# A change to a kernel

A Trainium2 kernel in raw Bass. Each change is traced through the code before it is run; then its result is given, and at the end why.

## The inputs

From the reference program:

~~~python
D_MODEL = 2048
BATCH = 1
SEQ = 256
DEPTH = 1
CHUNK = 64
Q_BLOCK = 128
ATTN_WIDTH = D_MODEL // 2
SSM_WIDTH = D_MODEL - ATTN_WIDTH
N_HEADS = 8
HEAD_DIM = ATTN_WIDTH // (2 * N_HEADS)
V_DIM = 2 * HEAD_DIM
ROT_DIM = HEAD_DIM // 4
ROPE_THETA = 500000.0
SSM_GROUP = 16
N_SSM_GROUPS = SSM_WIDTH // SSM_GROUP
SSM_STATE = 64
D_FF = 256 * ((8 * D_MODEL // 3 + 255) // 256)
IN_COLS = 3 * ATTN_WIDTH + SSM_WIDTH
N_MOD = 9
EPS = 1e-6
NEG_INF = -1e30
kernel_name = "hymba_diffattn_s5_macaron_block"
~~~

The reference program's inputs, by name, type and shape:

~~~text
x: float32 [1, 256, 2048]
c: float32 [1, 2048]
positions: int32 [1, 256]
w_ada: float32 [1, 2048, 18432]
b_ada: float32 [1, 18432]
ffn1_norm: float32 [1, 2048]
ffn1_w1: float32 [1, 2048, 5632]
ffn1_w3: float32 [1, 2048, 5632]
ffn1_w2: float32 [1, 5632, 2048]
mix_norm: float32 [1, 2048]
w_in: float32 [1, 2048, 4096]
q_norm: float32 [1, 64]
k_norm: float32 [1, 64]
lambda_q1: float32 [1, 64]
lambda_k1: float32 [1, 64]
lambda_q2: float32 [1, 64]
lambda_k2: float32 [1, 64]
attn_subln: float32 [1, 128]
ssm_a_re: float32 [1, 64, 64]
ssm_a_im: float32 [1, 64, 64]
ssm_log_dt: float32 [1, 64]
ssm_b_re: float32 [1, 64, 64, 16]
ssm_b_im: float32 [1, 64, 64, 16]
ssm_c_re: float32 [1, 64, 16, 64]
ssm_c_im: float32 [1, 64, 16, 64]
ssm_d: float32 [1, 64, 16]
w_glu: float32 [1, 1024, 1024]
b_glu: float32 [1, 1024]
ssm_out_norm: float32 [1, 1024]
w_out: float32 [1, 2048, 2048]
ffn2_norm: float32 [1, 2048]
ffn2_w1: float32 [1, 2048, 5632]
ffn2_w3: float32 [1, 2048, 5632]
ffn2_w2: float32 [1, 5632, 2048]
~~~

## The kernel

This version passes the check below. Parts that the changes do not touch are left out, as marked.

~~~python
from contextlib import ExitStack
import numpy as np
import concourse.bass as bass
from concourse import mybir
F32 = mybir.dt.float32
F32R = mybir.dt.float32r
I32 = mybir.dt.int32
ACT = mybir.ActivationFunctionType
ALU = mybir.AluOpType
AX = mybir.AxisListType
P = 128
D = 2048
T = 256
TT = T // P
KD = D // P
NB = 512
F = 5632
THIRDS = (4, 4, 3)
AW = 1024
SW = 1024
HEADS = 8
HD = 64
ROT = 16
GROUPS = 64
GC = 16
ST = 64
NT = GROUPS * ST // P
# ... lines 28 to 33 stand in the diff
TWO_PI = 2.0 * np.pi
C1 = 6.28125
C2 = float(np.float32(np.floor((TWO_PI - C1) * 2 ** 21) / 2 ** 21))
C3 = float(np.float32(TWO_PI - C1 - C2))
INV_FREQ = [float(v) for v in (np.float32(500000.0) ** (-np.arange(0, 16, 2, dtype=np.float32) / np.float32(16)))]
SIN_SCALE = float(np.nextafter(np.float32(TWO_PI), np.float32(0)))
FFN_QUADS = sum(8 * n + 4 * n for n in THIRDS)
Q_FFN1 = 0
Q_WIN = FFN_QUADS
Q_GLU = Q_WIN + 32
Q_OUT = Q_GLU + 4
Q_FFN2 = Q_OUT + 16
FFN_PAIRS = sum(n + 2 for n in THIRDS)
# ... lines 47 to 51 left out
T_H1 = 0
T_FFN1 = 8
T_H2 = T_FFN1 + 2 * sum(THIRDS)
T_U = T_H2 + 8
# ... lines 56 to 61 left out
T_AO = T_A2 + 2 * HEADS - A_FIRST
T_H3 = T_AO + 4
T_FFN2 = T_H3 + 8
# ... lines 65 to 75 left out
def build(nc, x, c, positions, w_ada, b_ada, ffn1_norm, ffn1_w1, ffn1_w3, ffn1_w2,
# ... lines 77 to 81 left out
    with ctx:
        def sb(name, shape, dt=F32):
            return ctx.enter_context(nc.sbuf_tensor(name, [P] + shape, dt))
        def overlay(first, *specs):
            with ExitStack() as s:
                if first:
                    s.enter_context(nc.sbuf_tensor(f"skip_{specs[0][0]}", [P, first // 4], F32))
                return [s.enter_context(nc.sbuf_tensor(n, [P] + shape, dt)) for n, shape, dt in specs]
        def sem(name):
            return ctx.enter_context(nc.semaphore(name))
        X = sb("X", [TT, D])
        raw = sb("raw", [4, 4, NB])
# ... lines 94 to 108 left out
        cond = sb("cond", [KD])
# ... lines 110 to 161 left out
        sm, pr, aw, at = overlay(
            24 * K, ("sm", [2, 2, T], F32), ("pr", [2, 2, T], F32), ("aw", [2, T], F32), ("at", [2, T], F32))
        (o_sq,) = overlay(58 * K, ("o_sq", [2, P], F32))
        def ps(name, n):
            return ctx.enter_context(nc.psum_tensor(name, [P, n, NB], F32))
        acc_a = ps("acc_a", 2)
        acc_b = ps("acc_b", 2)
        tr = ps("tr", 2)
        misc = ps("misc", 2)
        pairs = [acc_a, acc_b]
        raw_landed = [sem(f"raw_landed{i}") for i in range(4)]
        ada_landed = [sem(f"ada_landed{i}") for i in range(2)]
        rounded = sem("rounded")
# ... lines 175 to 180 stand in the diff
        tr_written = sem("tr_written")
        tr_hi = sem("tr_hi")
        tr_free = sem("tr_free")
        gate_diag = sem("gate_diag")
        gate_bcast = sem("gate_bcast")
        gate_saved = sem("gate_saved")
        x_added = sem("x_added")
        small_in = sem("small_in")
        x_in = sem("x_in")
        out_done = sem("out_done")
        const_ready = sem("const_ready")
        cols_t = sem("cols_t")
# ... lines 193 to 202 left out
        cond_r = sem("cond_ready")
# ... lines 204 to 253 left out
        def cols512(v, k, n):
            return v[:, 4 * k:4 * k + 4, bass.ds(n * NB, NB)]
        def thirds(q0, j0, t0):
            blk = 0
            for n in THIRDS:
                yield blk, n, q0, q0 + 8 * n, j0, t0
                blk, q0, j0, t0 = blk + n, q0 + 12 * n, j0 + n + 2, t0 + 2 * n
# ... lines 261 to 268 left out
        def ada_up(layer, t, s, i):
            if layer == 1 and t == 0:
                return ADA_UP1[0] + s // 4, 2 * i, s % 4, s // 4, False
            if s < 4 and (layer == 1 or t == 0):
                return (ADA_UP1[t], i, s, 1, True) if layer == 1 else (ADA_UP2, i, s, 0, not isinstance(i, int))
# ... lines 274 to 278 left out
        def ada_done_up(layer, t, s, i):
            if layer == 1 and t == 0:
                if s == 4:
                    return [(ADA_UP1[0], 2 * i, 0)]
                if s == 0 and not isinstance(i, int):
                    return [(ADA_UP1[0] - 1, 2 * i, 1)]
            elif s == 4 and layer == 1:
                return [(ADA_UP1[t], i, 1)]
            elif s == 4 and t == 0:
                return [(ADA_UP2, i, 0)]
            return []
        def ada_done_down(layer, t, s):
            if layer == 1 and t == 0 and s == 0:
                return [(ADA_UP1[0] + 2 * THIRDS[0] - 1, 0, 1)]
            if layer == 1 and s in (4, 8, min(12, 4 * THIRDS[t] - 1)):
# ... lines 294 to 299 stand in the diff
            return small[:, 96 + 8 * (i % 2):104 + 8 * (i % 2)]
        def tile_steps(s):
            if s < FIRST_STEP:
                return []
            return range((s - FIRST_STEP) * NT // (32 - FIRST_STEP), (s + 1 - FIRST_STEP) * NT // (32 - FIRST_STEP))
        block = ctx.enter_context(nc.Block())
        @block.sync
        def _(sp):
# ... lines 308 to 324 stand in the diff
            col(c.rearrange("a (k p) -> (a k) p", p=P), 0, 16, 1)
            col(ssm_a_re[0].rearrange("(r g) p -> r (g p)", g=2), 0, 32, 0)
            col(ssm_a_im[0].rearrange("(r g) p -> r (g p)", g=2), 32, 32, 0)
            sp.dma_start(small[64:96, 24:26], ssm_log_dt[0].rearrange("(r g) -> r g", g=2)).then_inc(small_in, 16)
            col(ffn1_norm.rearrange("a (k p) -> (a k) p", p=P), 16, 16, 1)
            col(mix_norm.rearrange("a (k p) -> (a k) p", p=P), 32, 16, 1)
            col(ffn2_norm.rearrange("a (k p) -> (a k) p", p=P), 48, 16, 1)
            col(ssm_out_norm.rearrange("a (k p) -> (a k) p", p=P), 64, 8, 1)
            col(attn_subln, 72, 1, 1)
            ba = b_ada.rearrange("a (k p) -> (a k) p", p=P)
            col(ba[0:128], 0, 128, 2)
            col(ba[128:144], 0, 16, 3)
            for dst, src in ((bnat_re, ssm_b_re), (bnat_im, ssm_b_im)):
                bv = src[0].rearrange("(r g) p c -> (g p) r c", g=2)
                sp.dma_start(dst[:], bv).then_inc(small_in, 16)
            for dst, src in ((cnat_re, ssm_c_re), (cnat_im, ssm_c_im)):
                cv = src[0].rearrange("(j g) c p -> (g c) j p", g=8)
                for h in range(2):
                    sp.dma_start(dst[:, :, 64 * h:64 * h + 64], cv).then_inc(small_in, 16)
            sp.dma_start(X[:], x_v).then_inc(x_in, 16)
            looped(sp, ADA_FIRST, load_first_ada)
# ... lines 346 to 353 stand in the diff
                            if a:
                                load_ada(*a[:3])
                    looped(sp, n, up)
                    for s in range(4 * n):
                        load_quad(qd + s, 0, cols512(w2[:, 4 * blk:4 * (blk + n)], s % n, s // n))
                        a = ada_down(layer, t, s)
                        if a:
                            load_ada(*a[:3])
            ffn(1, Q_FFN1, J_FFN1, T_FFN1, w1a, w3a, w2a)
            for s in range(32):
                load_quad(Q_WIN + s, 0, cols512(win_v, s % 4, WIN_JOBS[s // 4]))
                if s == 4:
                    sp.wait_ge(tr_free, T_H2 + 8)
                    sp.dma_start(dskip[:], ssm_d.rearrange("a g c -> a (g c)").to_broadcast([P, SW]))\
                        .then_inc(mix_in, 16)
                    sp.dma_start(qkn[:, 0], q_norm.to_broadcast([P, HD])).then_inc(mix2_in, 16)
                    sp.dma_start(qkn[:, 1], k_norm.to_broadcast([P, HD])).then_inc(mix2_in, 16)
                    sp.wait_ge(gain_ones, 1)
                    for w, gain in enumerate((q_norm, k_norm)):
                        for p0 in (ROT, HD + ROT):
                            sp.dma_start(gain_col[p0:p0 + HD - ROT, w:w + 1],
                                         gain[:, ROT:HD].rearrange("a d -> d a")).then_inc(mix2_in, 16)
                    for i, v in enumerate((lambda_q1, lambda_k1, lambda_q2, lambda_k2)):
                        sp.dma_start(lamv[:, i], v.to_broadcast([P, HD])).then_inc(mix2_in, 16)
                    sp.dma_start(posi[:], positions.rearrange("a (t p) -> p (a t)", p=P),
                                 allow_slow_non_contiguous=True).then_inc(mix2_in, 16)
                    sp.dma_start(posr[:], positions.to_broadcast([P, T])).then_inc(mix2_in, 16)
            for s in range(4):
                load_quad(Q_GLU + s, 0, cols512(glu_v, s % 2, s // 2))
            sp.wait_ge(ysum_ready, 2)
            sp.dma_start(bglu_b[:], b_glu.to_broadcast([P, SW])).then_inc(mix2_in, 16)
            for s in range(16):
                load_quad(Q_OUT + s, 0, cols512(wout_v, 2 * (1 - s // 8) + s % 2, s // 2 % 4))
            ffn(2, Q_FFN2, J_FFN2, T_FFN2, w1b, w3b, w2b)
            for n in range(4):
                sp.wait_ge(x_added, XA_FFN2 + 16 + 2 * n + 2)
                sp.dma_start(out_v[:, :, n * NB:(n + 1) * NB], X[:, :, n * NB:(n + 1) * NB]).then_inc(out_done, 16)
            sp.wait_ge(out_done, 64)
        @block.scalar
        def _(act):
            def round_quad(q, di):
                act.wait_ge(raw_landed[q % 4], 16 * (ADA_FIRST + q // 4 + 1) + 4 * di)
                if q >= 2 or not isinstance(di, int):
                    act.wait_ge(quads_used, q - 1 + di)
                nc.scalar.activation(w_hi[:, q % 2], raw[:, q % 4], ACT.Copy).then_inc(rounded, 1)
            def save_mod(b, db):
                act.wait_ge(cols_reduced, b + db + 1)
                nc.scalar.activation(mod[:, bass.ds(4 * b + 4 * db, 4)], misc[:, 0, 0:4], ACT.Copy).then_inc(mod_saved, 1)
            def h_norm(base, x_ready_n):
                if x_ready_n:
                    act.wait_ge(x_added, x_ready_n)
                else:
                    act.wait_ge(x_in, 16)
                for t in range(TT):
                    nc.scalar.activation(xs[:, t], X[:, t], ACT.Square, accum_out=ssq[:, t:t + 1]).then_inc(ssum, 1)
            def hi_scaled(bank, m, hi, k0, scale, bias):
                act.wait_ge(tr_written, bank + 1)
                for kk in range(2):
                    k = 2 * m + kk
                    last = nc.scalar.activation(hi[:, k0 + k], tr[:, bank % 2, kk * T:(kk + 1) * T], ACT.Identity,
                                                bias=bias(k), scale=scale(k))
                last.then_inc(tr_hi, 1)
# ... lines 416 to 425 stand in the diff
                                     tr[:, b], ACT.Copy).then_inc(tr_hi, 1)
            def save_gate(gg, n):
                act.wait_ge(gate_bcast, gg + 1)
                nc.scalar.activation(gate[:, n * NB:(n + 1) * NB], misc[:, 1], ACT.Copy).then_inc(gate_saved, 1)
            def ffn(layer, q0, j0, t0):
                for t, (blk, n, qu, qd, jp, tb) in enumerate(thirds(q0, j0, t0)):
                    def silu(i):
                        act.wait_ge(quads_used, qu + 4 + 8 * i)
                        if jp or not isinstance(i, int):
                            act.wait_ge(job_read[1], jp + i)
                        nc.scalar.activation(s1[:], acc_a[:], ACT.Silu).then_inc(job_read[0], 1)
# ... lines 437 to 443 stand in the diff
                                    hi_gt((tb, 2 * i - 2), i - 1, b)
                            if s == 5:
                                silu(i)
                            for b, db, _ in ada_done_up(layer, t, s - 1, i):
                                save_mod(b, db)
                    looped(act, n, up)
                    for s in range(4 * n):
                        round_quad(qd + s, 0)
                        if s == 2:
                            for b in range(2):
                                hi_gt((tb, 2 * n - 2), n - 1, b)
                        for b, db, _ in ada_done_down(layer, t, s - 1):
                            save_mod(b, db)
                        if t == 0 and s % n == 1:
                            save_gate((0, 8)[layer - 1] + s // n, s // n)
                    for b, db, _ in ada_done_down(layer, t, 4 * n - 1):
                        save_mod(b, db)
            def save_proj(j):
                act.wait_ge(quads_used, Q_WIN + 4 * j + 4)
# ... lines 463 to 467 left out
            for i, (c0, n) in enumerate(((0, 96), (96, 73), (C_BADA, 128), (C_BADA + 128, 16))):
                act.wait_ge(cols_t, i + 1)
                nc.scalar.activation(cols[:, c0:c0 + n], tr[:, i % 2, 0:n], ACT.Copy).then_inc(cols_saved, 1)
                if i == 1:
                    act.wait_ge(cols_saved, 2)
                    nc.scalar.activation(cond[:], cols[:, C_COND:C_COND + 16], ACT.Silu).then_inc(cond_r, 1)
# ... lines 474 to 478 left out
            act.wait_ge(dve_c, SSM_NF)
            nc.scalar.activation(sc[:, 5], sc[:, 4], ACT.Abs).then_inc(act_c, 1)
            nc.scalar.activation(sc[:, 6], sc[:, 4], ACT.Sin, scale=-SIN_SCALE).then_inc(act_c, 1)
            act.wait_ge(act_c, 3)
            nc.scalar.activation(sc[:, 7], sc[:, 5], ACT.Sin, scale=-SIN_SCALE, bias=half_pi[:, 0:1])\
                .then_inc(act_c, 1)
            save_mod(1, 0)
            save_mod(2, 0)
            for i in range(8):
                act.wait_ge(cols_t, 4 + i + 1)
                dst = (bt_re, bt_im)[i // 4][:, 2 * (i % 4):2 * (i % 4) + 2].rearrange("p a b -> p (a b)")
                nc.scalar.activation(dst, tr[:, i % 2, 0:256], ACT.Copy).then_inc(cols_saved, 1)
# ... lines 491 to 504 stand in the diff
                ins.then_inc(act_c, 1)
            def phase_parts(r):
                kp, xx, yy = parts[r % 2]
                if r >= 2:
                    act.wait_ge(nf_ready, r - 1)
                step(nc.scalar.activation(kp[:], iota_t[:], ACT.Identity, scale=psi[:, r:r + 1], bias=magic[:, 0:1]))
                nc.scalar.activation(xx[:], iota_t[:], ACT.Copy, scale=psi_hi[:, r:r + 1])
                nc.scalar.activation(yy[:], iota_t[:], ACT.Copy, scale=psi_lo[:, r:r + 1])
                act.wait_ge(act_c, steps[0])
                nc.scalar.activation(kp[:], kp[:], ACT.Identity, bias=magic[:, 1:2]).then_inc(parts_ready, 1)
            def angles():
                act.wait_ge(ang_ready, 1)
# ... lines 517 to 525 left out
                if r:
                    act.wait_ge(cs_ready, r)
                if r == 3:
                    act.wait_ge(u_scaled, 1)
                if r >= 4:
                    act.wait_ge(prods, r - 3)
                step(nc.scalar.activation(ab[:], nf[:, r % 2], ACT.Abs))
                nc.scalar.activation(cs[r % 4][:, 1], nf[:, r % 2], ACT.Sin, scale=-SIN_SCALE)
                act.wait_ge(act_c, steps[0])
                nc.scalar.activation(cs[r % 4][:, 0], ab[:], ACT.Sin, scale=-SIN_SCALE, bias=half_pi[:, 0:1])\
                    .then_inc(cs_ready, 1)
            def gelu(hf):
                act.wait_ge(ysum_ready, hf + 1)
# ... lines 539 to 545 stand in the diff
                if s == 9:
                    for m in range(4):
                        copy_bank(T_U + m, ut[:, 2 * m:2 * m + 2].rearrange("p k t -> p (k t)"))
                if s == 0:
                    phase_parts(0)
                    phase_parts(1)
                if s == 1 or s == 2:
                    cos_sin(s - 1)
                    phase_parts(s + 1)
                if s == 7:
                    angles()
                for r in tile_steps(s - 1):
                    if r + 2 < NT:
# ... lines 559 to 563 left out
            round_quad(Q_GLU + 1, 0)
# ... lines 565 to 580 left out
            round_quad(Q_GLU + 2, 0)
            save_gate(4, 0)
            round_quad(Q_GLU + 3, 0)
            sigmoid(0)
            round_quad(Q_OUT, 0)
# ... lines 586 to 593 left out
            round_quad(Q_OUT + 1, 0)
            sigmoid(1)
            def exps(i):
                act.wait_ge(mx_ready, i + 1)
                st = stat(i)
                for cc in range(2):
                    last = nc.scalar.activation(pr[:, i % 2, cc], sm[:, i % 2, cc], ACT.Exp, bias=st[:, cc:cc + 1],
                                                accum_out=st[:, 2 + cc:3 + cc])
                last.then_inc(p_ready, 1)
# ... lines 603 to 629 left out
            for s in range(8):
# ... lines 631 to 633 left out
                if s:
                    round_quad(Q_OUT + s + 1, 0)
                if steps:
                    attend(steps[1])
                if attention_steps(s) and attention_steps(s)[-1] == 2 * HEADS - 1:
                    output(2 * HEADS - 1)
            for m in range(4):
                bank = T_AO + m
                act.wait_ge(tr_written, bank + 1)
                nc.scalar.activation(h_hi[:, 2 * m:2 * m + 2].rearrange("p k t -> p (k t)"), tr[:, bank % 2], ACT.Copy,
                                     scale=small[:, 16:17]).then_inc(tr_hi, 1)
            for s in range(9, 16):
                round_quad(Q_OUT + s, 0)
# ... lines 647 to 653 stand in the diff
            chain = [0]
            rms = [0]
            added = [0]
            v = nc.vector
            def link(ins):
                chain[0] += 1
                ins.then_inc(dve_c, 1)
                dve.wait_ge(dve_c, chain[0])
            def split_quad(q, di):
                dve.wait_ge(rounded, q + 1 + di)
                if q >= 2 or not isinstance(di, int):
                    dve.wait_ge(quads_used, q - 1 + di)
                v.tensor_tensor(w_lo[:, q % 2], raw[:, q % 4], w_hi[:, q % 2].bitcast(F32), ALU.subtract)\
                    .then_inc(split, 1)
            def ada_quad(b, db, k, buf, strict=False):
                if b < ADA_FIRST:
                    src = raw[:, k]
                    dve.wait_ge(raw_landed[k], 16 * (b + 1))
# ... lines 672 to 686 stand in the diff
                dve.wait_ge(mod_saved, 12 * sub + 8)
                s0 = 48 * sub
                v.tensor_tensor(h_shift[:], mod[:, s0:s0 + 16], cols[:, C_BADA + s0:C_BADA + s0 + 16], ALU.add)
                link(v.tensor_tensor(gate_col[:], mod[:, s0 + 16:s0 + 32],
                                     cols[:, C_BADA + s0 + 16:C_BADA + s0 + 32], ALU.add))
                v.scalar_tensor_tensor(h_scale[:], gate_col[:], 1.0, cols[:, norm_c:norm_c + 16], ALU.add, ALU.mult)\
                    .then_inc(coef, 1)
                dve.wait_ge(coef, sub + 1)
            def inv_rms(ins):
                ins.then_inc(rms_in, 1)
                rms[0] += 1
                dve.wait_ge(rms_out, rms[0])
            def h_norm(ss0, dst, src):
                for t in range(TT):
                    rms[0] += 1
                    dve.wait_ge(rms_out, rms[0])
                    v.tensor_scalar(dst[:, t], src[:, t], rstd[:, t:t + 1], None, ALU.mult).then_inc(xs_ready, 1)
            def lo_scaled(bank, m, hi, lo, k0, scale, bias, tmp):
                dve.wait_ge(tr_hi, hi_count(bank) + 1)
                for kk in range(2):
                    k = 2 * m + kk
                    ins = v.tensor_scalar(tmp[:, m % 2, kk * T:(kk + 1) * T], tr[:, bank % 2, kk * T:(kk + 1) * T],
                                          scale(k), bias(k), ALU.mult, ALU.add)
                link(ins)
                v.tensor_tensor(lo[:, k0 + 2 * m:k0 + 2 * m + 2].rearrange("p k t -> p (k t)"), tmp[:, m % 2],
                                hi[:, k0 + 2 * m:k0 + 2 * m + 2].rearrange("p k t -> p (k t)").bitcast(F32),
                                ALU.subtract).then_inc(tr_free, 1)
# ... lines 714 to 723 stand in the diff
                v.tensor_tensor(gt_lo[:, dst].rearrange("p k t -> p (k t)"), tr[:, b],
                                gt_hi[:, dst].rearrange("p k t -> p (k t)").bitcast(F32), ALU.subtract)\
                    .then_inc(tr_free, 1)
            def add_x(pair, pi, job_quads, n, gsem):
                dve.wait_ge(quads_used, job_quads)
                if gsem is not None:
                    dve.wait_ge(gate_saved, gsem)
                if added[0]:
                    dve.wait_ge(x_added, added[0])
                added[0] += TT
                for t in range(TT):
                    ins = v.tensor_tensor(g[:, t], pairs[pair][:, t], gate[:, n * NB:(n + 1) * NB], ALU.mult)
# ... lines 736 to 740 left out
            def gate_column(sub, factor):
                dve.wait_ge(mod_saved, 12 * sub + 12)
                s0 = 48 * sub + 32
                link(v.tensor_tensor(gate_col[:], mod[:, s0:s0 + 16], cols[:, C_BADA + s0:C_BADA + s0 + 16], ALU.add))
                v.tensor_scalar(gate_col[:], gate_col[:], factor, None, ALU.mult).then_inc(gate_cols, 1)
            def ffn(layer, q0, j0, t0):
                for t, (blk, n, qu, qd, jp, tb) in enumerate(thirds(q0, j0, t0)):
                    def hidden(i, m):
                        dve.wait_ge(quads_used, qu + 8 + 8 * m)
                        dve.wait_ge(job_read[0], jp + m + 1)
                        dve.wait_ge(tr_written, tb + 2 * m)
                        v.tensor_tensor(g[:], s1[:], acc_b[:], ALU.mult).then_inc(job_read[1], 1)
                    def up(i):
                        peeled = isinstance(i, int)
# ... lines 755 to 761 stand in the diff
                                    lo_gt((tb, 2 * i - 2), i - 1, b)
                            a = ada_up(layer, t, s, i)
                            if a:
                                ada_quad(*a)
                    looped(dve, n, up)
                    if t == 0:
                        gate_column(2 * (layer - 1), 0.5)
                    for s in range(4 * n):
                        if s == 1:
                            hidden(None, n - 1)
                        split_quad(qd + s, 0)
                        if s == 2:
# ... lines 774 to 790 left out
            dve.wait_ge(cond_r, 1)
# ... lines 792 to 839 left out
                    hp, hc = slice(64 * h, 64 * h + 64), slice(GC * h, GC * h + GC)
                    ins = v.tensor_tensor(bpad_im[hp, :, hc], prod1[hp], prod2[hp], ALU.add)
                ins.then_inc(b_pad, 1)
            def ssm_c():
                dve.wait_ge(const_ready, 2)
                for i in range(4):
                    dve.wait_ge(cols_t, 12 + i + 1)
                    dst = (c_re_t, c_im_t)[i // 2]
                    sgn = (1.0, -1.0)[i // 2]
                    src = tr[:, i % 2].rearrange("p (r g c) -> p r g c", g=2, c=GC)
                    for h in range(2):
                        hp, hc = slice(64 * h, 64 * h + 64), slice(GC * h, GC * h + GC)
# ... lines 852 to 873 stand in the diff
                dve.wait_ge(cs_ready, r + 1)
                bu = misc[:, r % 2].rearrange("p (a t) -> p a t", a=2)
                csr = cs[r % 4]
                if r:
                    dve.wait_ge(zin_ready, r)
                v.tensor_tensor(p1[:], csr, bu, ALU.mult)
                v.tensor_tensor(p2[:, 0], csr[:, 0], bu[:, 1], ALU.mult)
                v.tensor_tensor(p2[:, 1], csr[:, 1], bu[:, 0], ALU.mult).then_inc(bu_read, 1)
            def scan_input(r):
                dve.wait_ge(bu_read, r + 1)
                if r == 1:
                    dve.wait_ge(u_scaled, 1)
# ... lines 886 to 912 left out
            def prepare_attention():
# ... lines 914 to 929 left out
                v.tensor_copy(chunk_c[:], posi[:])
                link(v.tensor_copy(chunk_r[:], posr[:]))
                for t in range(TT):
                    ins = v.tensor_scalar(early_mask[:, t], chunk_r[:], chunk_c[:, t:t + 1], NEG, ALU.is_gt, ALU.mult)
                link(ins)
                v.tensor_tensor(lamv[:, 0], lamv[:, 0], lamv[:, 1], ALU.mult)
                link(v.tensor_tensor(lamv[:, 2], lamv[:, 2], lamv[:, 3], ALU.mult))
                v.tensor_reduce(small[:, 0:1], lamv[:, 0], AX.X, ALU.add)
                v.tensor_reduce(small[:, 1:2], lamv[:, 2], AX.X, ALU.add).then_inc(lam_in, 1)
                dve.wait_ge(lam_ex, 1)
                link(v.tensor_tensor(small[:, 4:5], small[:, 3:4], small[:, 2:3], ALU.subtract))
                link(v.tensor_scalar(small[:, 4:5], small[:, 4:5], LAM_INIT, None, ALU.subtract))
# ... lines 942 to 948 stand in the diff
                if s == FIRST_STEP:
                    dve.wait_ge(trig_ready, 1)
                    for w in range(2):
                        for e, (fn, half) in enumerate(((0, 0), (1, 1), (1, 0), (0, 1))):
                            ins = v.tensor_tensor(rope_g[:, w, e], cs_pos[:, fn],
                                                  qkn[:, w, 8 * half:8 * half + 8].unsqueeze(1).to_broadcast([P, TT, 8]),
                                                  ALU.mult)
                    link(ins)
                    turn(0)
                    scan_input(0)
                for r in tile_steps(s - 1):
                    if r + 1 < NT:
# ... lines 961 to 967 left out
            split_quad(Q_GLU + 1, 0)
# ... lines 969 to 996 left out
            split_quad(Q_GLU + 2, 0)
            rotate(0, q_tok)
            sum_squares(1)
            split_quad(Q_GLU + 3, 0)
# ... lines 1001 to 1016 left out
            split_quad(Q_OUT, 0)
            split_quad(Q_OUT + 1, 0)
            glu_gate(0)
            def maxima(i):
# ... lines 1021 to 1024 left out
                for cc in range(2):
                    ins = v.scalar_tensor_tensor(sm[:, i % 2, cc], misc[:, i % 2, cc * T:(cc + 1) * T], HD ** -0.5,
# ... lines 1027 to 1055 left out
            for s in range(8):
# ... lines 1057 to 1059 left out
                if s:
                    split_quad(Q_OUT + s + 1, 0)
# ... lines 1062 to 1068 left out
                av = ao[:, t].rearrange("p (h d) -> p h d", d=P)
                ins = v.tensor_tensor(av, av, small[:, 32 + 8 * t:40 + 8 * t].unsqueeze(2).to_broadcast([P, 8, P]),
                                      ALU.mult)
            ins.then_inc(ao_ready, 1)
            out_sum(3)
            for m in range(4):
                lo_scaled(T_AO + m, m, h_hi, h_lo, 0, lambda k: small[:, 16:17], lambda k: small[:, 20:21], ev_tmp)
            for s in range(9, 16):
                split_quad(Q_OUT + s, 0)
                if s % 2 == 0:
                    out_sum(s // 2 - 1)
            out_sum(7)
            split_quad(Q_FFN2, 0)
# ... lines 1082 to 1088 stand in the diff
            g_ = nc.gpsimd
            chain = [0]
            rms = [0]
            def link(ins):
                chain[0] += 1
                ins.then_inc(pool_c, 1)
                pool.wait_ge(pool_c, chain[0])
            def inv_rms(ready, n, dst, src, width):
                pool.wait_ge(ready, n)
                link(g_.tensor_scalar(dst, src, 1.0 / width, EPS, ALU.mult, ALU.add))
                g_.tensor_tensor(dst, dst, small[:, 64:64 + dst.shape[-1]], ALU.pow).then_inc(rms_out, 1)
            def h_norm(ss0, width):
                for t in range(TT):
                    inv_rms(ssum, ss0 + t + 1, rstd[:, t:t + 1], ssq[:, t:t + 1], width)
            def gate_groups(sub, first=0, end=4):
                pool.wait_ge(gate_cols, sub + 1)
                for n in range(first, end):
                    gg = 4 * sub + n
# ... lines 1107 to 1159 left out
        def _(pe):
            mm = nc.tensor.matmul
            def quad(q, di, hi, lo, k0, pair, start, stop, middle=None):
                pe.wait_ge(split, q + 1 + di)
                r = q % 2
                for kk in range(4):
                    if kk == 2 and middle:
                        middle()
                    for t in range(TT):
                        st, sp_ = start and kk == 0, stop and kk == 3
                        bank = pairs[pair][:, t]
                        lh, ll = hi[:, k0 + kk, t * P:(t + 1) * P], lo[:, k0 + kk, t * P:(t + 1) * P]
                        mm(bank, lh, w_hi[:, r, kk], start=st, stop=False)
                        mm(bank, lh, w_lo[:, r, kk], start=False, stop=False)
                        last = mm(bank, ll, w_hi[:, r, kk], start=False, stop=sp_)
                last.then_inc(quads_used, 1)
            def transposes(bank, dbank, b, src):
                if isinstance(dbank, int) and bank + dbank < 2:
                    pass
                else:
                    pe.wait_ge(tr_free, bank - 1 + dbank)
                for kk in range(2):
                    for t in range(TT):
                        last = nc.tensor.transpose(tr[:, b, kk * T + t * P:kk * T + (t + 1) * P], src(kk, t), ident[:])
                last.then_inc(tr_written, 1)
            def rows_to_cols(bank0, n, tok, xs_n, srcsem, first=0):
                pe.wait_ge(srcsem, xs_n)
                for m in range(first, n):
# ... lines 1188 to 1200 stand in the diff
                if gg:
                    pe.wait_ge(gate_saved, gg)
                mm(misc[:, 1], ones[:], diag[:], start=True, stop=True).then_inc(gate_bcast, 1)
            def ffn(layer, q0, j0, t0, xs_n):
                for t, (blk, n, qu, qd, jp, tb) in enumerate(thirds(q0, j0, t0)):
                    def hidden_t(m):
                        pe.wait_ge(job_read[1], jp + m + 1)
                        for b in range(2):
                            transposes(tb + b, 2 * m, b, lambda kk, tt: g[:, tt, (2 * b + kk) * P:(2 * b + kk + 1) * P])
                    def up(i):
                        peeled = isinstance(i, int)
                        for s in range(8):
                            if s % 4 == 0 and (jp or not peeled):
                                pe.wait_ge(job_read[s // 4], jp + i)
                            if t == 0 and peeled and s < 4:
                                pe.wait_ge(tr_free, t0 - 8 + 2 * s + 2)
                            quad(qu + s, 8 * i, h_hi, h_lo, 4 * (s % 4), s // 4, s % 4 == 0, s % 4 == 3)
                            if s == 0 and not peeled:
                                hidden_t(i - 1)
                            if t == 0 and peeled and s < 2:
# ... lines 1221 to 1224 left out
                    for s in range(4 * n):
# ... lines 1226 to 1231 left out
                            pe.wait_ge(tr_free, tb + 2 * n)
                        elif s == 0:
                            pe.wait_ge(tr_free, tb + 2 * n - 2)
                        quad(qd + s, 0, gt_hi, gt_lo, 4 * k, j % 2, k == 0, k == n - 1)
                        if s == 0:
                            hidden_t(n - 1)
                        for a in ada_done_down(layer, t, s):
                            reduce_ada(*a)
            pe.wait_ge(const_ready, 1)
            pe.wait_ge(small_in, SMALL_IN)
            pe.wait_ge(dt_spread, 1)
            for i, n in enumerate((96, 73, 128, 16)):
# ... lines 1244 to 1249 stand in the diff
                    pe.wait_ge(b_pad, 3)
                    for i in range(8):
                        pe.wait_ge(cols_saved, 4 + i - 1)
                        src = (bpad_re, bpad_im)[i // 4]
                        for kk in range(2):
                            m = 2 * (i % 4) + kk
                            last = nc.tensor.transpose(tr[:, i % 2, kk * P:(kk + 1) * P],
                                                       src[:, 4 * m:4 * m + 4].rearrange("p a b -> p (a b)"), ident[:])
                        last.then_inc(cols_t, 1)
                if b == 3:
                    for i in range(4):
                        if i < 2:
# ... lines 1262 to 1264 left out
                        for kk in range(4):
                            last = nc.tensor.transpose(tr[:, i % 2, kk * P:(kk + 1) * P],
                                                       (cnat_re, cnat_im)[i // 2][:, 4 * (i % 2) + kk], ident[:])
                        last.then_inc(cols_t, 1)
            pe.wait_ge(c_saved, 4)
            rows_to_cols(T_H1, 4, xs, 2, xs_ready)
            ffn(1, Q_FFN1, J_FFN1, T_FFN1, 2)
            rows_to_cols(T_H2, 4, xs, 4, xs_ready)
            def drive(r):
# ... lines 1274 to 1276 left out
                for e, bt in enumerate((bt_re, bt_im)):
                    last = mm(misc[:, r % 2, e * T:(e + 1) * T], bt[p0:p0 + 32, k], ut[p0:p0 + 32, k],
                              start=True, stop=True, tile_position=(p0, 0))
                last.then_inc(bu_ready, 1)
            def read_out(r):
# ... lines 1282 to 1284 left out
                for t in range(TT):
                    for e, ct in enumerate((c_re_t, c_im_t)):
                        last = mm(tr[:, t, 32 * (r % 16):32 * (r % 16) + 32], back[:, r % 2, e, 0, t * P:(t + 1) * P],
                                  ct[:, r], start=(e == 0), stop=(e == 1))
                last.then_inc(y_done, 1)
            for s in range(32):
# ... lines 1291 to 1293 left out
                if j == 0:
                    pe.wait_ge(tr_free, T_H2 + 2 * k + 2)
# ... lines 1296 to 1304 left out
                quad(Q_WIN + s, 0, h_hi, h_lo, 4 * k, j % 2, k == 0, k == 3, middle)
                if s < 2:
                    rows_to_cols(T_H2, 6 + 2 * s, xs, 4, xs_ready, 4 + 2 * s)
# ... lines 1308 to 1332 left out
            def scores(i):
# ... lines 1334 to 1336 left out
                for cc in range(2):
# ... lines 1338 to 1340 left out
                    mm(misc[:, i % 2, cc * T:(cc + 1) * T], qt[c0:c0 + HD, h, t * P:(t + 1) * P],
                       kt[c0:c0 + HD, h], start=True, stop=True, tile_position=(c0, 0))\
                        .then_inc((sc_half, sc_ready)[cc], 1)
            def heads_out(i):
                pe.wait_ge(at_ready, i + 1)
                for kk in range(2):
                    last = mm(tr[:, i % 2, T:T + P], at[:, i % 2, kk * P:(kk + 1) * P],
                              v_tok[:, kk, (i // 2) * P:(i // 2 + 1) * P], start=(kk == 0), stop=(kk == 1))
                last.then_inc(o_ready, 1)
            def attend(i):
# ... lines 1351 to 1354 left out
                for kk in range(2):
                    last = nc.tensor.transpose(tr[:, i % 2, kk * P:(kk + 1) * P], aw[:, i % 2, kk * P:(kk + 1) * P],
                                               ident[:])
                last.then_inc(tr_written, 1)
# ... lines 1359 to 1385 left out
            rows_to_cols(T_H3, 4, xs, 8, xs_ready)
            ffn(2, Q_FFN2, J_FFN2, T_FFN2, 8)
# ... lines 1388 to 1406 left out
~~~

## The check

Each version is built for the chip and then run in the instruction-level simulator with its race detector on. The run must end, and the outputs must be finite and agree with the reference within bounds. A version can fail by a data race, a semaphore race, a deadlock, NaN or inf, wrong values, a read of memory that it has not written, or a refusal by the build. The simulator fills memory that was never written with NaN and refuses most reads of bytes that still belong to an earlier tile.

## Change 1, to the kernel above

~~~diff
--- before.py
+++ after.py
@@ -28,6 +28,7 @@
 EPS = 1e-6
 LAM_INIT = 0.8 - 0.6
 ADA_FIRST = 8
+ADA_PE_FMA = 8 * ADA_FIRST
 NEG = -1e30
 MAGIC = 1.5 * 2.0 ** 23
 MAGIC16 = 1.5 * 2.0 ** 7
@@ -175,6 +176,7 @@
         split = sem("split")
         quads_used = sem("quads_used")
         job_read = [sem("job_a_read"), sem("job_b_read")]
+        ada_pe = sem("ada_pe")
         ada_fma = sem("ada_fma")
         cols_reduced = sem("cols_reduced")
         mod_saved = sem("mod_saved")
@@ -294,6 +296,7 @@
                 m = (s + 1) // 4 - 1
                 return [(ADA_DOWN1[t] + m, 0, m % 2)]
             return []
+        QUADS_IN_H = [{2: 0, 4: 1, 6: 2}, {6: 2}, {6: 2}]
         def attention_steps(s):
             return [A_FIRST + 2 * s, A_FIRST + 2 * s + 1] if A_FIRST + 2 * s < 2 * HEADS else []
         def stat(i):
@@ -308,17 +311,22 @@
             def load_quad(q, di, src):
                 if q >= 4 or not isinstance(di, int):
                     sp.wait_ge(split, q - 3 + di)
+                elif q < 2:
+                    sp.wait_ge(ada_pe, 2 * ADA_FIRST - 1 + q)
                 else:
-                    sp.wait_ge(ada_fma, 4 * (ADA_FIRST * 4 - 4 + q) + 4)
+                    sp.wait_ge(ada_fma, ADA_PE_FMA - 4 + 4 * (q - 2))
                 sp.dma_start(raw[:, q % 4], src).then_inc(raw_landed[q % 4], 16)
             def load_ada(b, db, k):
                 if 4 * b + k >= 4 * ADA_FIRST + 2 or not isinstance(db, int):
-                    sp.wait_ge(ada_fma, 4 * (4 * b + k) - 4 + 16 * db)
+                    sp.wait_ge(ada_fma, 4 * (4 * b + k) - 4 - ADA_PE_FMA + 16 * db)
                 sp.dma_start(ada[:, k % 2], cols512(ada_v, k, b + db)).then_inc(ada_landed[k % 2], 16)
             def load_first_ada(b):
                 for k in range(4):
                     if not isinstance(b, int):
-                        sp.wait_ge(ada_fma, 16 * b + 4 * k - 12)
+                        if k < 2:
+                            sp.wait_ge(ada_pe, 2 * b + k - 1)
+                        else:
+                            sp.wait_ge(ada_fma, 8 * b + 4 * k - 12)
                     sp.dma_start(raw[:, k], cols512(ada_v, k, b)).then_inc(raw_landed[k], 16)
             def col(src, r0, n, tile, width=P):
                 sp.dma_start(rows[r0:r0 + n, tile, 0:width], src).then_inc(small_in, 16)
@@ -346,8 +354,13 @@
             def ffn(layer, q0, j0, t0, w1, w3, w2):
                 for t, (blk, n, qu, qd, _, _) in enumerate(thirds(q0, j0, t0)):
                     def up(i):
+                        ahead = t == 0 and isinstance(i, int)
+                        if ahead:
+                            for s in range(4):
+                                load_quad(qu + s, 8 * i, cols512(w1, s, blk + i))
                         for s in range(8):
-                            load_quad(qu + s, 8 * i, cols512((w1, w3)[s // 4], s % 4, blk + i))
+                            if not (ahead and s < 4):
+                                load_quad(qu + s, 8 * i, cols512((w1, w3)[s // 4], s % 4, blk + i))
                             if layer == 2 and t == 0 and s == 0 and isinstance(i, int):
                                 sp.wait_ge(x_added, XA_FFN2)
                             a = ada_up(layer, t, s, i)
@@ -416,10 +429,13 @@
             def hi_plain(bank, dst):
                 act.wait_ge(tr_written, bank + 1)
                 nc.scalar.activation(dst, tr[:, bank % 2], ACT.Copy).then_inc(tr_hi, 1)
-            def h_make(sub, bank0):
+            def h_make(sub, bank0, q0):
                 act.wait_ge(coef, sub + 1)
                 for m in range(8):
+                    if m in QUADS_IN_H[sub]:
+                        round_quad(q0 + QUADS_IN_H[sub][m], 0)
                     hi_scaled(bank0 + m, m, h_hi, 0, lambda k: h_scale[:, k:k + 1], lambda k: h_shift[:, k:k + 1])
+                round_quad(q0 + 3, 0)
             def hi_gt(bank, dk, b):
                 act.wait_ge(tr_written, bank[0] + b + 1 + bank[1])
                 nc.scalar.activation(gt_hi[:, bass.ds(4 * dk + 2 * b, 2)].rearrange("p k t -> p (k t)"),
@@ -437,7 +453,7 @@
                     def up(i):
                         peeled = isinstance(i, int)
                         for s in range(8):
-                            if not (t == 0 and peeled and s < 2):
+                            if not (t == 0 and peeled and s < 4):
                                 round_quad(qu + s, 8 * i)
                             if s == 2 and not peeled:
                                 for b in range(2):
@@ -491,14 +507,12 @@
             h_norm(0, 0)
             for b in range(3, ADA_FIRST):
                 save_mod(b, 0)
-            round_quad(Q_FFN1, 0)
-            round_quad(Q_FFN1 + 1, 0)
-            h_make(0, T_H1)
+            h_make(0, T_H1, Q_FFN1)
             ffn(1, Q_FFN1, J_FFN1, T_FFN1)
             round_quad(Q_WIN, 0)
             round_quad(Q_WIN + 1, 0)
             h_norm(1, 24)
-            h_make(1, T_H2)
+            h_make(1, T_H2, Q_WIN)
             steps = [5]
             def step(ins):
                 steps[0] += 1
@@ -539,7 +553,7 @@
                 yv = u_tok[:, :, hf * NB:(hf + 1) * NB]
                 nc.scalar.activation(yv, yv, ACT.Gelu_apprx_tanh).then_inc(yg_ready, 1)
             for s in range(33):
-                if s >= 2:
+                if s >= 4:
                     round_quad(Q_WIN + s, 0)
                 if s % 4 == 1 and s > 4:
                     save_proj(s // 4 - 1)
@@ -647,7 +661,7 @@
             round_quad(Q_FFN2, 0)
             round_quad(Q_FFN2 + 1, 0)
             h_norm(2, XA_FFN2)
-            h_make(2, T_H3)
+            h_make(2, T_H3, Q_FFN2)
             ffn(2, Q_FFN2, J_FFN2, T_FFN2)
         @block.vector
         def _(dve):
@@ -672,15 +686,17 @@
                 else:
                     src = ada[:, k % 2]
                     dve.wait_ge(ada_landed[k % 2], 16 * (2 * (b - ADA_FIRST) + k // 2 + 1) + 32 * db)
-                if k == 0 and b >= 2:
+                if k == (2 if b < ADA_FIRST else 0) and b >= 2:
                     dve.wait_ge(cols_reduced, b + db if strict else b - 1 + db)
+                first = 8 if b < ADA_FIRST else 0
+                before = 8 * b - first if b < ADA_FIRST else 16 * b - ADA_PE_FMA
                 for kk in range(4):
                     n = 4 * k + kk
                     dst, w, s = acc[:, buf, n % 2], src[:, kk], cond[:, n:n + 1]
-                    if n < 2:
+                    if n < first + 2:
                         ins = v.tensor_scalar(dst, w, s, None, ALU.mult)
                     else:
-                        dve.wait_ge(ada_fma, 16 * b + 16 * db + n - 1)
+                        dve.wait_ge(ada_fma, before + 16 * db + n - 1)
                         ins = v.scalar_tensor_tensor(dst, w, s, dst, ALU.mult, ALU.add)
                     ins.then_inc(ada_fma, 1)
             def coefficients(sub, norm_c):
@@ -714,10 +730,13 @@
             def lo_plain(bank, hi, lo):
                 dve.wait_ge(tr_hi, hi_count(bank) + 1)
                 v.tensor_tensor(lo, tr[:, bank % 2], hi.bitcast(F32), ALU.subtract).then_inc(tr_free, 1)
-            def h_make(bank0):
+            def h_make(sub, bank0, q0):
                 for m in range(8):
+                    if m in QUADS_IN_H[sub]:
+                        split_quad(q0 + QUADS_IN_H[sub][m], 0)
                     lo_scaled(bank0 + m, m, h_hi, h_lo, 0, lambda k: h_scale[:, k:k + 1],
                               lambda k: h_shift[:, k:k + 1], s1)
+                split_quad(q0 + 3, 0)
             def lo_gt(bank, dk, b):
                 dve.wait_ge(tr_hi, hi_count(bank[0]) + b + 1 + bank[1])
                 dst = bass.ds(4 * dk + 2 * b, 2)
@@ -755,7 +774,7 @@
                         for s in range(8):
                             if s == 1 and not peeled:
                                 hidden(i, i - 1)
-                            if not (t == 0 and peeled and s < 2):
+                            if not (t == 0 and peeled and s < 4):
                                 split_quad(qu + s, 8 * i)
                             if s == 2 and not peeled:
                                 for b in range(2):
@@ -852,22 +871,20 @@
                         ins = v.tensor_scalar(dst[hp, 16 * (i % 2):16 * (i % 2) + 16, hc], src[hp, :, h], sgn, None, ALU.mult)
                     ins.then_inc(c_saved, 1)
             for b in range(ADA_FIRST):
-                for k in range(4):
+                for k in range(2, 4):
                     ada_quad(b, 0, k, b % 2)
                 if b < 4:
                     (ssm_rates, ssm_f, ssm_b, ssm_c)[b]()
                 if b == 5:
                     h_norm(0, xs, X)
             coefficients(0, C_N1)
-            split_quad(Q_FFN1, 0)
-            split_quad(Q_FFN1 + 1, 0)
-            h_make(T_H1)
+            h_make(0, T_H1, Q_FFN1)
             ffn(1, Q_FFN1, J_FFN1, T_FFN1)
             split_quad(Q_WIN, 0)
             split_quad(Q_WIN + 1, 0)
             coefficients(1, C_N2)
             h_norm(2, xs, X)
-            h_make(T_H2)
+            h_make(1, T_H2, Q_WIN)
             gate_column(1, 1.0)
             def turn(r):
                 dve.wait_ge(bu_ready, r + 1)
@@ -942,7 +959,7 @@
                 link(v.tensor_scalar(small[:, 16:17], cols[:, C_SUBLN:C_SUBLN + 1], 1.0 - LAM_INIT, None, ALU.mult))
                 link(v.memset(small[:, 20:21], 0.0))
             for s in range(33):
-                if s >= 2:
+                if s >= 4:
                     split_quad(Q_WIN + s, 0)
                 if s == 6:
                     prepare_attention()
@@ -1082,7 +1099,7 @@
             split_quad(Q_FFN2 + 1, 0)
             coefficients(2, C_N3)
             h_norm(6, xs, X)
-            h_make(T_H3)
+            h_make(2, T_H3, Q_FFN2)
             ffn(2, Q_FFN2, J_FFN2, T_FFN2)
         @block.gpsimd
         def _(pool):
@@ -1188,13 +1205,24 @@
                     transposes(bank0 + m, 0, (bank0 + m) % 2,
                                lambda kk, t: tok[:, t, (2 * m + kk) * P:(2 * m + kk + 1) * P])
             def reduce_ada(b, db, buf):
-                pe.wait_ge(ada_fma, 16 * b + 16 + 16 * db)
                 if not (isinstance(db, int) and b + db == 0):
                     pe.wait_ge(mod_saved, b + db)
+                if b < ADA_FIRST:
+                    for k in range(2):
+                        pe.wait_ge(raw_landed[k], 16 * (b + 1))
+                        for kk in range(4):
+                            for j in range(4):
+                                last = mm(misc[:, 0, j:j + 1], raw[:, k, kk, j * P:(j + 1) * P],
+                                          cond[:, 4 * k + kk:4 * k + kk + 1], start=(k + kk + j == 0), stop=False)
+                        last.then_inc(ada_pe, 1)
+                    pe.wait_ge(ada_fma, 8 * b + 8)
+                else:
+                    pe.wait_ge(ada_fma, 16 * b + 16 - ADA_PE_FMA + 16 * db)
                 for j in range(4):
                     for e in range(2):
                         last = mm(misc[:, 0, j:j + 1], acc[:, buf, e, j * P:(j + 1) * P], ones[:, 0:1],
-                                  start=(e == 0), stop=(e == 1))
+                                  start=(e == 0 and b >= ADA_FIRST),
+                                  stop=(e == 1 and (j == 3 or b >= ADA_FIRST)))
                 last.then_inc(cols_reduced, 1)
             def spread_gate(gg):
                 pe.wait_ge(gate_diag, gg + 1)
@@ -1244,6 +1272,7 @@
                 if i >= 2:
                     pe.wait_ge(cols_saved, i - 1)
                 nc.tensor.transpose(tr[:, i % 2, 0:n], rows[0:n, i], ident[0:n, 0:n]).then_inc(cols_t, 1)
+            pe.wait_ge(cond_r, 1)
             for b in range(ADA_FIRST):
                 reduce_ada(b, 0, b % 2)
                 if b == 2:
~~~

### Trace

1. The diff, in order.
- `ADA_PE_FMA = 64` and semaphore `ada_pe` are new. `QUADS_IN_H` maps an h tile index to a weight quad.
- SP: `load_quad` (q<4), `load_ada` and `load_first_ada` get new thresholds. `up` loads four quads first when t==0 and peeled.
- ACT: `h_make` rounds quads inside its loop. FFN skips s<4 when peeled, and the w_in loop starts rounding at s=4.
- DVE: `ada_quad` does only k=2,3 for b<8, with new counts. `h_make` splits quads inside its loop, with the same skips.
- PE: `reduce_ada` multiplies raw[:,0..1] by `cond` into misc bank 0. A `cond_r` wait is added.

2. Does the DVE accumulation count correctly? For b<8, n runs 8..15 and `first = 8`, so n=8,9 initialise both `acc` halves. `before = 8b-8`, so n=10 waits for 8b+1, which is the increment of n=8; n=15 waits for 8b+6, the increment of n=13. For b=8, `before` is 128-64=64, which is exactly 8 blocks of 8. The reuse wait moved to k==2: b=2 waits `cols_reduced` 1, the last read of buffer 0. The first writer is still the one that waits.

3. Do SP's raw reloads wait for the right readers?
- Slots 0 and 1 are now read only by PE. For b=1, k=0 the wait is `ada_pe` 1, and for k=1 it is 2. For b=7, k=1 it is 14, which is block 6's second increment.
- Slots 2 and 3: b=1,k=2 waits for 4 and k=3 for 8. b=7,k=3 waits for 56, the end of block 6.
- Quads 0 and 1 wait for `ada_pe` 15 and 16; quads 2 and 3 wait for `ada_fma` 60 and 64. Each is the last reader of its slot.
- `load_ada` at index 34 waits for 136-4-64=68, the end of index 32.

PE's `raw_landed[k]` wait of 16(b+1) cannot be filled by a later transfer, because that transfer is issued only after PE's `ada_pe` increment. The increment rides on the last matmul that reads slot k, and matmuls complete in program order.

4. Is the new matmul right in operands and value? `raw` and `cond` are both float32 in SBUF. The stationary operand is 128×128, the moving one 128×1, and the output is one fp32 column of 128 partitions. Chunk 4k+kk of the rows meets cond column 4k+kk, the same pairing that DVE uses. Summing over partitions directly equals accumulating and then reducing with `ones`. `cond` is written by the Silu activation that increments `cond_r`, and PE now waits for it. That activation needs only the second transpose, which PE has already issued; transposes 2 and 3 wait for `cols_saved` 1 and 2, both earlier on ACT. No cycle forms.

5. Does one start flag serve four columns? `start=(k + kk + j == 0)` is true only for the first matmul of the block. The Trainium skill's PSUM page states that this clears the written bits of the whole 2 KiB bank on the quadrants written, here all four. Columns 1 to 3 therefore overwrite on first touch at k=kk=0, and later passes add. The closing `ones` matmuls use start False for b<8, so they add the k=2,3 part. No other matmul is issued between them on PE. For b>=8 the flags reduce to the old ones.

6. Can ACT still be reading misc bank 0 when PE starts early? `pe.wait_ge(mod_saved, b + db)` stands before the new matmuls for b>=1. For block 0, any earlier user of misc would lie in left-out lines; the printed startup uses `tr` only. `save_mod` waits for `cols_reduced`, incremented on the final matmul. The read stays closed.

7. Startup liveness at the interlocked blocks. PE after block 2 waits for `b_pad` 3, from `ssm_b`, which DVE runs after block 2's quads. Those need raw 2 and 3 of block 2, loaded once PE has consumed block 1's raw 0 and 1. Meanwhile SP may stop at block 4 k=0 on `ada_pe` 7, but block 3's loads need only `ada_pe` 5 and 6 and fma 20 and 24, all reached. DVE block 3 precedes `ssm_c`, and PE's `reduce_ada(3)` precedes the transposes that `ssm_c` needs. It moves on.

8. Can rounding inside `h_make` deadlock? For sub 0, PE transposes tiles 0..3 and then runs quad 0, which needs `tr_free` 2 and split 1. ACT rounds quad 0 at m=2, after tiles 0 and 1; DVE splits it at its own m=2, after two `tr_free` increments. Tile 4's transpose is a later one in PE's stream (the w_in loop prints the pattern: tiles 4,5 after quad 0 and 6,7 after quad 1; the FFN lines are left out).
- At m=4 ACT rounds quad 1, which has no `quads_used` wait, before it waits for `tr_written` of tile 4. DVE splits it before lo 4. PE's quad 1 needs `tr_free` 4, true by then.
- At m=6 quad 2 waits `quads_used` 1, true once quad 0 ran, which precedes tile 4. Quad 2 on PE needs `tr_free` 6, already reached.
- After m=7 quad 3 waits `quads_used` 2; quad 1 precedes tile 6. PE's quad 3 gets its `tr_free` 8 and split 4.

9. Slot safety there: quad 2 overwrites w_hi[0] and w_lo[0] only after quad 0's `quads_used`, and quad 0 itself waited for split 1, so DVE's read of w_hi[0] is also over. Counts of `rounded` and `split` still rise in quad order on both engines, since the s<4 skips in FFN and w_in match the quads moved. For subs 1 and 2, quads 0 and 1 remain rounded ahead, quad 2 sits at m=6 and quad 3 at the end: the same relation.

10. Does `ahead` starve anyone? In layer 1 quads 0..3 wait only on block-7 readers. Index 32 and 33 loads follow, and 34 waits for DVE's first ada quad in `up(0)`, which needs no further raw quad. Quad 4 then waits split 1, already past. In layer 2 the furthest early load, Q_FFN2+3, waits split Q_FFN2+1 in count terms (q-3 = Q_FFN2, the count after Q_FFN2-1), reached before `h_make`. The `x_added` wait still precedes the layer's first ada load.

11. Correction to step 10: the wait `split >= q-3` for Q_FFN2+3 is simply count Q_FFN2, i.e. quads through Q_FFN2-1 split; that is the quad that last held the slot, and it is split before Q_FFN2. The conclusion stands.

12. In the w_in phase ACT's quads 2 and 3 now precede `phase_parts`. They need PE's quads Q_WIN and Q_WIN+1, which already had to finish before tiles 4 and 6. Any `middle` at s=0,1 is in left-out lines; tiles 4..7 already depended on those quads in the earlier order.

13. Weighing: every threshold recounts exactly, and no cycle appears. The riskiest new access is the shared PSUM accumulation of four columns under one start flag, closed by the bank-wide clear and by `start=(k + kk + j == 0)`. Next is the reload of raw 0 and 1, closed by `sp.wait_ge(ada_pe, 2 * b + k - 1)`. The forecast is that the version passes.

Verdict before the run: it passes the check (chance of passing: 86 in 100).

### Result

The version failed with a data race.

~~~text
RaceCondition: Single-core race (core 0)
READ(raw) without proper synchronization with prior op WRITE(raw) that updates raw_landed1 to 176, but this READ only waited on raw_landed1 >= 160. The prior op is SDMA packets on HWDGE queue of SP (qSPDynamicHW) engines 0,1,2,3,4,5,6,7,8,9,10,11,12,13,14,15 (#68 on engine 0).
Prior Instruction I-179 :  SP DMACopy out=[dt.float32@raw_set+2048:[[8192, 128], [512, 4], [1, 512]], R64[SP_bcreg0_lo:SP_bcreg0_hi]] in=[dt.float32@in_ffn1_w1_set:R[SP_tmp_177][[5632, 128], [720896, 4], [1, 512]], R64[SP_bcreg0_lo:SP_bcreg0_hi]] queue=qSPDynamicHW mode=Copy oob_is_err=True cce_op=AluOpType.bypass single_packet=False ant_dge_precooked=True  update:S[raw_landed1]+=16
Current Instruction I-8108 :  PE Matmult wait:S[raw_landed1]>=128 out=[dt.float32@misc_set:[[1024, 128], [1, 1]]] in=[dt.float32@cond_set+4:[[16, 128], [1, 1]], dt.float32@raw_set+2048:[[8192, 128], [1, 128]]] start_tensor_calc=False stop_tensor_calc=False tile_size=(128, 128) tile_position=(0, 0) 
~~~

## Trying a fix

The PE Matmult reads raw slot 1 and cond column 4, so k=1, kk=0; its wait of 128 is 16*(b+1) with b=7. The prior SP DMACopy writes w1 there: 176 is the eleventh load of slot 1, eight startup loads plus quads 1, 5 and 9. This read is therefore in the looped FFN. `ada_done_up` passes `(ADA_UP1[0] - 1, 2 * i, 1)` with a register `i`; `ADA_UP1[0]` is likely 8. The base is 7, but the block is 7+2i, at least 9, held in `ada`. The change's `if b < ADA_FIRST` in `reduce_ada` tests the base alone and sends it to raw. The branch and both flags must demand a constant `db` too. The printed `ada_quad` calls keep base and block on one side.

~~~diff
--- before.py
+++ after.py
@@ -1208,5 +1208,6 @@
                 if not (isinstance(db, int) and b + db == 0):
                     pe.wait_ge(mod_saved, b + db)
-                if b < ADA_FIRST:
+                on_raw = isinstance(db, int) and b + db < ADA_FIRST
+                if on_raw:
                     for k in range(2):
                         pe.wait_ge(raw_landed[k], 16 * (b + 1))
@@ -1222,6 +1223,6 @@
                     for e in range(2):
                         last = mm(misc[:, 0, j:j + 1], acc[:, buf, e, j * P:(j + 1) * P], ones[:, 0:1],
-                                  start=(e == 0 and b >= ADA_FIRST),
-                                  stop=(e == 1 and (j == 3 or b >= ADA_FIRST)))
+                                  start=(e == 0 and not on_raw),
+                                  stop=(e == 1 and (j == 3 or not on_raw)))
                 last.then_inc(cols_reduced, 1)
             def spread_gate(gg):
~~~

Looped calls with base 7 now skip raw and wait for `ada_fma` 16*7+16-64+32*i: 96 at i=1, the end of block 9. They regain start at e=0 and stop at e=1 per column, and raise no `ada_pe`. The eight startup reductions keep a constant `db` and the new path. No count or space is added. The remaining risk is a later fault in the w_in or second FFN phase that the first race hid; it appears small. Chance of passing: 88 in 100.

The patched version passed the check.

The pass confirms that `on_raw` cures the race and uncovered no second fault; no run tested the branch and flag hunks apart, and the patched version was not run on a chip. The startup path stays whole, so nothing the change set out to do is given up. "`ADA_UP1[0]` is likely 8" guessed at a left-out line, though the message's wait bears it out. The call of `reduce_ada` in PE's `up` is in left-out lines too; that it follows `ada_done_up` is read from ACT's printed `save_mod` loop and from PE's printed call in the down loop. No other printed place needs mending.

## Why change 1 failed

A branch chosen while the program is built sees only the constant base, while the block is `b + db`. Before the change `reduce_ada` had one path, which read no `raw` and carried `16 * db` in its wait. A chip would be harmed: by the Trainium skill's DMA page, landed data is known only from the full semaphore count, and even in order the products would add FFN weights to the modulation.

The trace in hindsight. Step 5's "For b>=8 the flags reduce to the old ones" holds for the argument `b`, but it was taken to cover every block from 8 on, treating `b` as the block number. Step 3 likewise closed "cannot be filled by a later transfer" after recounting only the startup call, where `db` is 0, and step 13 claimed "every threshold recounts exactly". No step ran `reduce_ada` from the FFN loop.

The printed code would have shown it. `ADA_UP1` itself is not printed, but `2 * (b - ADA_FIRST)` in `ada_quad` starts the streamed blocks at 8, and `ada_up` points to `ADA_UP1[0]` as the first of them. The new branch's `16 * (b + 1)` and `8 * b + 8` also lack the `db` term that the old wait had.

Step 10's "waits split Q_FFN2+1 in count terms" was also false; step 11 corrected it to Q_FFN2. The startup counts in steps 2 and 3 hold.

To carry over. When a change branches a shared helper on a base index, run it from every caller with the loop offset added, especially a base of one less than the boundary. A new wait that drops an offset the old wait carried is a reason to look for such a caller.
